# A change to a kernel

A Trainium2 kernel in Tile. Each change is traced through the code before it is run; then its result is given, and at the end why.

## The reference

~~~python
import math
import jax, jax.numpy as jnp
from jax import lax
import numpy as np
D_MODEL = 2048
BATCH = 1
SEQ = 512
DEPTH = 1
CHUNK = 64
N_META = 16
D_RWKV = 1024
RWKV_HEAD = 64
N_RWKV_HEADS = D_RWKV // RWKV_HEAD
D_DECAY_LORA = 64
D_AAA_LORA = 64
D_CONV = 1024
CONV_GROUP = 64
CONV_WIDTH = 3
RMS_EPS = 1e-6
LNX_EPS = 64e-5
RW_COLS = 4 * D_RWKV + D_DECAY_LORA + D_AAA_LORA
CV_COLS = 4 * D_CONV
IN_COLS = RW_COLS + CV_COLS
D_MIX = D_RWKV + D_CONV
kernel_name = "hymba_rwkv7_shortconv_block"
def _rmsnorm(x, g):
    xf = x.astype(jnp.float32)
    y = xf * lax.rsqrt(jnp.mean(xf * xf, axis=-1, keepdims=True) + RMS_EPS)
    return (y * g.astype(jnp.float32)).astype(x.dtype)
def _rwkv7_recurrence(r, decay, k, v, kk, b):
    bsz, L, H, N = r.shape
    xs = tuple(jnp.moveaxis(t.astype(jnp.float32), 1, 0) for t in (r, decay, k, v, kk, b))
    def step(S, inp):
        r_t, w_t, k_t, v_t, kk_t, b_t = inp
        sa = jnp.einsum('bhvk,bhk->bhv', S, kk_t)
        S = (S * w_t[:, :, None, :]
             - sa[..., None] * b_t[:, :, None, :]
             + v_t[..., None] * k_t[:, :, None, :])
        y_t = jnp.einsum('bhvk,bhk->bhv', S, r_t)
        return S, y_t
    S0 = jnp.zeros((bsz, H, N, N), jnp.float32)
    S, y_meta = lax.scan(step, S0, tuple(t[:N_META] for t in xs))
    real = tuple(t[N_META:].reshape((-1, CHUNK) + t.shape[1:]) for t in xs)
    def chunk_step(S, chunk):
        return lax.scan(step, S, chunk)
    S, y_real = lax.scan(chunk_step, S, real)
    y = jnp.concatenate([y_meta, y_real.reshape((-1,) + y_real.shape[2:])], axis=0)
    return jnp.moveaxis(y, 0, 1).astype(r.dtype)
def _causal_depthwise_conv(u, w):
    C = u.shape[-1]
    return lax.conv_general_dilated(
        u, w[:, None, :].astype(u.dtype),
        window_strides=(1,), padding=[(CONV_WIDTH - 1, 0)],
        dimension_numbers=('NWC', 'WIO', 'NWC'),
        feature_group_count=C)
def setup_inputs(seed: int = 0) -> dict:
    key = jax.random.key(seed)
    ks = jax.random.split(key, 20)
    f32 = jnp.float32
    x = jax.random.normal(ks[0], (BATCH, SEQ, D_MODEL), f32)
    meta_tokens = jax.random.normal(ks[1], (N_META, D_MODEL), f32)
    norm_in_g = 1.0 + 0.05 * jax.random.normal(ks[2], (DEPTH, D_MODEL), f32)
    w_in = jax.random.normal(ks[3], (DEPTH, D_MODEL, IN_COLS), f32) * D_MODEL ** -0.5
    mu_shift = jax.random.uniform(ks[4], (DEPTH, RW_COLS), f32)
    w0 = jax.random.uniform(ks[5], (DEPTH, D_RWKV), f32, minval=-6.0, maxval=1.0)
    w_lora_up = jax.random.normal(ks[6], (DEPTH, D_DECAY_LORA, D_RWKV), f32) * D_DECAY_LORA ** -0.5
    a0 = 0.1 * jax.random.normal(ks[7], (DEPTH, D_RWKV), f32)
    a_lora_up = jax.random.normal(ks[8], (DEPTH, D_AAA_LORA, D_RWKV), f32) * D_AAA_LORA ** -0.5
    k_k = 0.85 + 0.05 * jax.random.normal(ks[9], (DEPTH, D_RWKV), f32)
    k_a = 1.0 + 0.05 * jax.random.normal(ks[10], (DEPTH, D_RWKV), f32)
    r_k = 0.1 * jax.random.normal(ks[11], (DEPTH, N_RWKV_HEADS, RWKV_HEAD), f32)
    lnx_g = 1.0 + 0.05 * jax.random.normal(ks[12], (DEPTH, D_RWKV), f32)
    lnx_b = 0.01 * jax.random.normal(ks[13], (DEPTH, D_RWKV), f32)
    conv_w = jax.random.normal(ks[14], (DEPTH, CONV_WIDTH, D_CONV), f32) * CONV_WIDTH ** -0.5
    w_out = jax.random.normal(ks[15], (DEPTH, D_MIX, D_MODEL), f32) * D_MIX ** -0.5
    norm_f_g = 1.0 + 0.05 * jax.random.normal(ks[16], (D_MODEL,), f32)
    return {"x": x, "meta_tokens": meta_tokens, "norm_in_g": norm_in_g, "w_in": w_in,
            "mu_shift": mu_shift, "w0": w0, "w_lora_up": w_lora_up, "a0": a0,
            "a_lora_up": a_lora_up, "k_k": k_k, "k_a": k_a, "r_k": r_k,
            "lnx_g": lnx_g, "lnx_b": lnx_b, "conv_w": conv_w, "w_out": w_out,
            "norm_f_g": norm_f_g}
def reference(x, meta_tokens, norm_in_g, w_in, mu_shift, w0, w_lora_up, a0, a_lora_up,
              k_k, k_a, r_k, lnx_g, lnx_b, conv_w, w_out, norm_f_g):
    bsz = x.shape[0]
    meta = jnp.broadcast_to(meta_tokens[None].astype(x.dtype), (bsz, N_META, D_MODEL))
    h_res = jnp.concatenate([meta, x], axis=1)
    L = h_res.shape[1]
    H, N = N_RWKV_HEADS, RWKV_HEAD
    for l in range(DEPTH):
        hn = _rmsnorm(h_res, norm_in_g[l])
        P = hn @ w_in[l]
        Pr, Pc = P[..., :RW_COLS], P[..., RW_COLS:]
        prev = jnp.pad(Pr[:, :-1], ((0, 0), (1, 0), (0, 0)))
        Pr = Pr + (prev - Pr) * mu_shift[l]
        r = Pr[..., 0 * D_RWKV:1 * D_RWKV]
        k = Pr[..., 1 * D_RWKV:2 * D_RWKV]
        v = Pr[..., 2 * D_RWKV:3 * D_RWKV]
        g_r = Pr[..., 3 * D_RWKV:4 * D_RWKV]
        wl = Pr[..., 4 * D_RWKV:4 * D_RWKV + D_DECAY_LORA]
        al = Pr[..., 4 * D_RWKV + D_DECAY_LORA:]
        w_raw = -jax.nn.softplus(-(w0[l] + jnp.tanh(wl) @ w_lora_up[l])) - 0.5
        decay = jnp.exp(-jnp.exp(w_raw.astype(jnp.float32)))
        a = jax.nn.sigmoid(a0[l] + al @ a_lora_up[l])
        kk = (k * k_k[l]).reshape(bsz, L, H, N)
        kk = kk / jnp.maximum(jnp.linalg.norm(kk.astype(jnp.float32), axis=-1, keepdims=True), 1e-12).astype(kk.dtype)
        k = k * (1.0 + (a - 1.0) * k_a[l])
        rh = r.reshape(bsz, L, H, N)
        kh = k.reshape(bsz, L, H, N)
        vh = v.reshape(bsz, L, H, N)
        ah = a.reshape(bsz, L, H, N)
        y = _rwkv7_recurrence(rh, decay.reshape(bsz, L, H, N), kh, vh, kk, kk * ah)
        yf = y.astype(jnp.float32)
        mean = jnp.mean(yf, axis=-1, keepdims=True)
        var = jnp.mean(jnp.square(yf - mean), axis=-1, keepdims=True)
        yn = ((yf - mean) * lax.rsqrt(var + LNX_EPS)).reshape(bsz, L, D_RWKV)
        yn = (yn * lnx_g[l] + lnx_b[l]).astype(x.dtype)
        bonus = jnp.sum(rh * kh * r_k[l], axis=-1, keepdims=True) * vh
        y_a = (yn + bonus.reshape(bsz, L, D_RWKV)) * jax.nn.silu(g_r)
        Bg = Pc[..., 0 * D_CONV:1 * D_CONV]
        Cg = Pc[..., 1 * D_CONV:2 * D_CONV]
        hc = Pc[..., 2 * D_CONV:3 * D_CONV]
        g_c = Pc[..., 3 * D_CONV:4 * D_CONV]
        y_b = Bg * _causal_depthwise_conv(Cg * hc, conv_w[l]) * jax.nn.silu(g_c)
        mix = jnp.concatenate([y_a, y_b], axis=-1)
        h_res = h_res + mix @ w_out[l]
    out = _rmsnorm(h_res, norm_f_g)
    return out[:, N_META:]
_drawn_inputs = setup_inputs
def setup_inputs(seed=0):
    import zlib
    import numpy as np
    out = dict(_drawn_inputs(seed))
    spreads = {}
    factors = {'w_lora_up': 3.754,
     'a0': 5.063,
     'k_k': 12.272,
     'k_a': 3.761,
     'lnx_g': 3.981,
     'lnx_b': 28.445}
    for name, (base, spread) in spreads.items():
        noise = np.random.default_rng([zlib.crc32(name.encode()), seed]).standard_normal(out[name].shape)
        drawn = base * np.exp(spread * noise) if base else spread * noise
        out[name] = __import__('jax').numpy.asarray(drawn.astype(out[name].dtype))
    for name, factor in factors.items():
        out[name] = (out[name] * factor).astype(out[name].dtype)
    return out
~~~

## The kernel

This version passes the check below. Parts that the changes do not touch are left out, as marked.

~~~python
from contextlib import ExitStack, nullcontext
import numpy as np
import concourse.bass as bass
import concourse.tile as tile
from concourse import mybir
from concourse._compat import with_exitstack
F32 = mybir.dt.float32
F32R = mybir.dt.float32r
AF = mybir.ActivationFunctionType
ALU = mybir.AluOpType
AX = mybir.AxisListType
PSUM = bass.MemoryType.PSUM
# ... lines 13 to 17 left out
META = 16
# ... lines 19 to 34 left out
FW = dict(
    evac=34, start=1062, lora=2200, gram=8000, gram_b=13500, gram2=5500, misc=2000, v=2000, vt=1000, solve=39000, solve_first=42000,
    tr=3200, lev=3000, cp=4200, out=1500, begin=22800, p=2900, u=2900, s=4800, last=3700, mix=2600,
)
AHEAD, WEIGHTS = 6000, 3000
SLOT, XROW, OUT_AT = 1152, 640, 112
# ... lines 41 to 60 left out
def hymba_kernel(ctx: ExitStack, tc: tile.TileContext, xt, xtok, front, w_in, w_out, pv, lup, cst, gf, out):
# ... lines 62 to 91 left out
    def column(j):
        what = plan[j][0]
        return {"B": 0, "gc": 0, "C": 16}.get(what, 64 if what in ("k", "v", "lora") else 80)
# ... lines 95 to 105 left out
    def split_w(q, rq, eng):
        hi, lo = slot_of(q)
        nc.scalar.copy(hi, rq)
        low[q] = eng.tensor_tensor(out=lo, in0=rq, in1=hi.bitcast(F32), op=ALU.subtract).ins
        quarters[q] = (hi, lo)
# ... lines 111 to 121 left out
    cq = ph2.enter_context(tc.tile_pool(name="cq", bufs=1, side="right", reuse_waits="tile"))
# ... lines 123 to 159 left out
    def view(tag, n):
# ... lines 161 to 163 left out
        }.get(tag, [P, 2, NCH, P])
# ... lines 165 to 171 left out
    def split_x(kt, cols=slice(0, L)):
        gain = ng[:, kt : kt + 1]
        hi, lo = [real(t, kt, cols.start - META, cols.stop - META) for t in (xh, xl)]
        nc.scalar.activation(hi, raw[kt][:, cols], AF.Copy, scale=gain)
        return nc.vector.scalar_tensor_tensor(
            out=lo, in0=raw[kt][:, cols], scalar=gain, in1=hi.bitcast(F32), op0=ALU.mult, op1=ALU.subtract
# ... lines 178 to 187 left out
    def split_piece(n, a, t):
        hi, lo = quarters[2 * n]
        cols = slice(a, a + t.shape[1])
        nc.scalar.copy(hi[:, cols], t)
        nc.vector.tensor_tensor(out=lo[:, cols], in0=t, in1=hi[:, cols].bitcast(F32), op=ALU.subtract)
# ... lines 193 to 278 left out
    def steps(ps, ranges, k4, q, ks=range(4), rs_=range(2), broad=0):
        hi, lo = quarters[q]
        for r, (a, b) in enumerate(ranges):
# ... lines 282 to 286 left out
            for j, (k, n) in enumerate(order):
                kt = 4 * k4 + k
                w = slice(k * P, (k + 1) * P)
                ww, xx = ((hi, xh), (hi, xl), (lo, xh))[n]
# ... lines 291 to 346 left out
    def use_lora(ps):
# ... lines 348 to 353 left out
        for j, t in enumerate((th, al)):
            nc.scalar.copy(la[0:64, j], t)
            nc.vector.tensor_tensor(out=la[64:128, j], in0=t, in1=la[0:64, j].bitcast(F32), op=ALU.subtract)
# ... lines 357 to 359 left out
    def use(what, i, ps):
# ... lines 361 to 367 left out
        elif what in ("r", "g"):
            t = cq.tile([P, SEQ], F32, tag=f"r{i % 2}" if what == "r" else "g", name=f"{what}{i}")
            shift_real(ps, tile_of[what] + i, f"{what}{i}", t, HEAD if (what, i) == ("r", 0) else TAIL)
            if what == "g":
                gate(t, f"r{i}")
                later(14000, lambda: nc.sync.dma_start(gated[i], t))
# ... lines 374 to 401 left out
        else:
# ... lines 403 to 407 left out
            o = direct.get(8 + i, cv)
            nc.vector.scalar_tensor_tensor(out=o, in0=cv, scalar=0.5, in1=g, op0=ALU.mult, op1=ALU.mult)
            if o is cv:
                later(9000, lambda: nc.sync.dma_start(mixd[8 + i], cv))
# ... lines 412 to 438 left out
    def mains():
# ... lines 440 to 444 left out
        for k in range(4):
            for n, (ps, rg) in enumerate(four):
                if k == n == 0:
                    hi, lo = quarters[0]
                    for ww, xx, first in ((hi, xh, True), (lo, xh, False), (hi, xl, False)):
# ... lines 450 to 483 left out
    def later(ns, fn, due=False):
        pending.append((clock[0] + ns, fn, due))
        pending.sort(key=lambda e: e[0])
    def run_pending(upto, due=False):
        k = 0
        while k < len(pending) and pending[k][0] <= upto:
            if due and not pending[k][2]:
# ... lines 491 to 515 left out
    def low_rank(i, j, up, w0, name, pad):
        t = tr(name)
        nc.gpsimd.memset(t[:, META:CH], pad)
        hi, lo = up
        for a, b in ((0, 272), (272, L)):
            z = pz.tile([P, b - a], F32, tag="tz", name=f"{name}_{a}")
            nc.tensor.matmul(z, hi[:, j], la[:, j, a:b], start=True, stop=False)
            nc.tensor.matmul(z, lo[:, j], la[:, j, a:b], start=False, stop=True)
# ... lines 524 to 534 left out
        return t.rearrange("p (c s) -> p c s", s=CH)
    def lora_up(i):
        raw = cq.tile([P, 2, P], F32, tag="lur", name=f"lur{i}")
        hi = cq.tile([P, 2, P], F32R, tag="luh", name=f"luh{i}")
        lo = cq.tile([P, 2, P], F32R, tag="lul", name=f"lul{i}")
        nc.sync.dma_start(raw, lup[i])
        nc.scalar.copy(hi, raw)
        nc.vector.tensor_tensor(out=lo, in0=raw, in1=hi.bitcast(F32), op=ALU.subtract)
        return hi, lo
    def split(t, name, n):
        hi = tr(f"{name}_h", F32R)[:, 0:n]
        lo = tr(f"{name}_l", F32R)[:, 0:n]
        nc.scalar.copy(hi, t)
        nc.vector.tensor_tensor(out=lo, in0=t, in1=hi.bitcast(F32), op=ALU.subtract)
        return hi, lo
    heads = [(h, slice(64 * h, 64 * h + 64), slice(64 - 64 * h, 128 - 64 * h)) for h in range(2)]
    place = [(i % 2) * 4 + i // 2 for i in range(NPAIR)]
    dd = keep.tile([P, NCH, NPAIR], F32, name="dd")
    def spot(i, row, rows_n, c0, cn, step, o, n):
        d = opd[i]
        return bass.AP(
            tensor=d.tensor, offset=d.offset + (c0 * P + row) * OPW + o, ap=[[OPW, rows_n], [step * P * OPW, cn], [1, n]]
        )
    def stash(i, src, o, n, row=0, rows_n=P, c0=0, cn=NCH, step=1):
        nc.sync.dma_start(spot(i, row, rows_n, c0, cn, step, o, n), src)
    def behind(dst, src):
        with tc.issue_after(state["dma"]):
            nc.sync.dma_start(dst, src)
    def stash_later(ns, *a):
        later(ns, lambda: stash(*a))
    part_k, part_r, half_r = [cq.tile([P, 32], F32, name=n) for n in ("part_k", "part_r", "half_r")]
    for t in (part_k, part_r, half_r):
        nc.gpsimd.memset(t, 0.0)
    def block_sums(x, name, o):
        n = x.shape[1]
        t = tr(f"{name}_t")[:, 0:n]
        nc.vector.transpose(t, x)
        nc.vector.tensor_reduce(
            out=o[:, 0 : n // 32], in_=t.rearrange("p (b s) -> p b s", s=32), op=ALU.add, axis=AX.X
        )
        return o
    def prepare(i):
        p = i % 2
        until("k", i)
        k = got["k", i]
        ar = cq.tile([P, NCH, 2, CH], F32, tag="ar", name=f"ar{i}")
        bk = cq.tile([P, NCH, 3, CH], F32, tag="bk", name=f"bk{i}")
        e1 = cq.tile([P, NCH, CH + 1], F32, tag="e1", name=f"e1{i}")
        up = lora_up(i)
        fill(FW["start"] if i else 6700)
        tz = low_rank(i, 0, up, hv[:, 0, i : i + 1], f"tz{i}", -1.0)
        ta = low_rank(i, 1, up, hv[:, 1, i : i + 1], f"ta{i}", 0.0)
        nc.gpsimd.tensor_scalar(out=tz, in0=tz, scalar1=1.0, scalar2=None, op0=ALU.add)
        cc = tr(f"cc{i}")
        nc.vector.tensor_tensor_scan(cc, smask.rearrange("p c s -> p (c s)"), tz, 0.0, op0=ALU.mult, op1=ALU.add)
        nc.gpsimd.memset(e1[:, :, 0:1], 1.0)
        nc.scalar.activation(e1[:, :, 1 : CH + 1], c3(cc), AF.Exp, scale=ALPHA)
        e2 = tr(f"e2{i}")
        nc.scalar.activation(e2, cc, AF.Exp, scale=-ALPHA)
        te = tr(f"te{i}")
        nc.vector.scalar_tensor_tensor(out=te, in0=ta, scalar=1.0, in1=e2, op0=ALU.add, op1=ALU.mult)
        nc.vector.scalar_tensor_tensor(
            out=bk[:, :, 1], in0=c3(k), scalar=hv[:, 2, i : i + 1], in1=c3(te), op0=ALU.mult, op1=ALU.mult
        )
        nc.gpsimd.tensor_scalar(
            out=ta, in0=ta, scalar1=hv[:, 3, i : i + 1], scalar2=hv[:, 4, i : i + 1], op0=ALU.mult, op1=ALU.add
        )
        nc.vector.scalar_tensor_tensor(
            out=ar[:, :, 0], in0=c3(k), scalar=col(V_KK, i), in1=e1[:, :, 0:CH], op0=ALU.mult, op1=ALU.mult
        )
        nc.vector.tensor_tensor(out=ta, in0=ta, in1=k, op=ALU.mult)
        nc.vector.tensor_tensor(out=bk[:, :, 0], in0=c3(ta), in1=c3(e2), op=ALU.mult)
        nc.scalar.copy(bk[64:128, :, 2], bk[64:128, :, 0])
        nc.gpsimd.tensor_copy(dd[:, :, place[i]], e1[:, :, CH])
        nc.gpsimd.memset(ar[:, 0, 1], 0.0)
        until("r", i)
        r = got["r", i]
        nc.vector.tensor_tensor(
            out=ar[:, 1:NCH, 1], in0=c3(r), in1=e1[:, 1:NCH, 1 : CH + 1], op=ALU.mult
        )
# ... lines 615 to 621 stand in the diff
            for h, hs, ho in heads:
                nc.tensor.matmul(
                    z[h][:, c - c0],
                    bk[hs, c, h : h + 2, :].rearrange("p a s -> p (a s)"),
                    ar[hs, c].rearrange("p a s -> p (a s)"),
                    start=True, stop=True,
                )
        def masked(z, c0, c1):
            with ahead():
                for h in range(2):
                    state["masked"] = nc.vector.tensor_tensor(
                        out=gt[:, h, c0:c1],
                        in0=z[h],
                        in1=gmask[:, h].unsqueeze(1).to_broadcast([P, c1 - c0, P]),
                        op=ALU.mult,
                    ).ins
        za = [pz.tile([P, 4, P], F32, tag="tz", name=f"g{i}_0_{h}") for h in range(2)]
        zc = [pi.tile([P, 4, P], F32, tag=("misc", "ser")[h], name=f"g{i}_4_{h}") for h in range(2)]
        ze = [pm.tile([P, 1, P], F32, tag="main", name=f"g{i}_8_{h}") for h in range(2)]
        blocks = [(za, 0, 4), (zc, 4, 8), (ze, 8, 9)]
        if i == 2:
            blocks = blocks[2:] + blocks[:2]
        for z, a, b in blocks:
            for c in range(a, b):
                gram(z, c, a)
        for z, a, b in blocks:
            masked(z, a, b)
        sq = tr(f"sq{i}")
        nc.scalar.activation(sq, k, AF.Square, scale=col(V_KK, i))
        with tc.issue_after(state["masked"]):
            ns = block_sums(sq, f"sq{i}", part_k)
            nt = cq.tile([P, 32], F32, tag="nst", name=f"nst{i}")
            nc.vector.transpose(nt, ns)
            bs = block_sums(r, f"rk{i}", part_r)
            for a in (32, 96):
                nc.vector.tensor_copy(half_r[a - 32 : a], bs[a : a + 32])
            nc.vector.tensor_tensor(out=bs[0:96], in0=bs[0:96], in1=half_r[0:96], op=ALU.add)
            bt_ = cq.tile([P, 32], F32, tag="bst", name=f"bst{i}")
            nc.vector.transpose(bt_, bs)
# ... lines 661 to 667 stand in the diff
            run_pending(float("inf"))
        bt = cq.tile([P, NCH - 1, 2, CH // 2, 2], F32, tag="bt", name=f"bt{i}")
        nc.scalar.copy(bk[0:64, 0 : NCH - 1, 2], bk[64:128, 0 : NCH - 1, 1])
        nc.scalar.copy(bk[64:128, 0 : NCH - 1, 0], bk[0:64, 0 : NCH - 1, 1])
        for a in range(2):
            nc.vector.transpose(bt[:, :, :, :, a], bk[:, 0 : NCH - 1, 2 * a].rearrange("p c (t s) -> p c t s", t=2))
        sg = dp.tile([SCR], F32, tag="sg", name=f"sg{i}")
        sx = scr_x[i % 2]
        def rows(t, h):
            return bass.AP(tensor=t.tensor, offset=t.offset + h * 4 * NCH * BLK, ap=[[CH, CH], [4 * BLK, NCH], [1, CH]])
        for h in range(2):
            for u in range(2):
                o = 64 * h + 32 * u
                behind(
                    bass.AP(tensor=sg.tensor, offset=sg.offset + (18 * h + u) * 1024, ap=[[32, 32], [2048, NCH], [1, 32]]),
                    gt[o : o + 32, 1 - h, :, 32 * u : 32 * u + 32],
                )
        behind(sn.rearrange("(p s) -> p s", s=32), nt)
        NB = 8 * NCH
        d = cq.tile([NB, 256], F32, tag="d", name=f"d{i}").rearrange("p (s t) -> p s t", t=16)
        stash_later(1500, i, ar.rearrange("p c a s -> p c (a s)"), O_AR, 2 * CH)
        for h, hs, ho in heads:
            stash_later(9500 + 2500 * h, i, gt[:, h], O_G + P * h, P)
        nd2 = cq.tile([NB, 2, 16], F32, tag="nd2", name=f"nd2{i}")
        nd = cq.tile([NB, 16], F32, tag="nd", name=f"nd{i}")
        for u in range(2):
            behind(
                d[u : NB : 2],
                bass.AP(tensor=sg.tensor, offset=sg.offset + u * 528, ap=[[1024, 4 * NCH], [32, 16], [1, 16]]),
            )
        for h in range(2):
            behind(
                nd2[36 * h : 36 * h + 36],
                bass.AP(tensor=sn.tensor, offset=sn.offset + 2048 * (1 - h), ap=[[16, 36], [1024, 2], [1, 16]]),
            )
        y = cq.tile([NB, 256], F32, tag="y", name=f"y{i}").rearrange("p (s t) -> p s t", t=16)
        nc.gpsimd.memset(y, 0.0)
        with tc.issue_after(state["masked"]):
            nc.vector.tensor_tensor(out=nd, in0=nd2[:, 0], in1=nd2[:, 1], op=ALU.add)
        nc.vector.tensor_scalar(out=nd, in0=nd, scalar1=1e-24, scalar2=None, op0=ALU.max)
        nc.vector.reciprocal(nd, nd)
        yf = y.rearrange("p s t -> p (s t)")
        df = d.rearrange("p s t -> p (s t)")
        prod = tr(f"prod{i}")[0:NB, 0:512]
        tt = cq.tile([NB, 64], F32, tag="tt", name=f"tt{i}")
        nc.vector.tensor_copy(yf[:, 0:256:17], nd)
        nc.vector.tensor_tensor(out=tt[:, 0:8], in0=df[:, 1:256:34], in1=nd[:, 0:16:2], op=ALU.mult)
        nc.vector.tensor_tensor(out=yf[:, 1:256:34], in0=tt[:, 0:8], in1=nd[:, 1:16:2], op=ALU.mult)
        def sub(x, r0, c0, dims):
            return bass.AP(tensor=x.tensor, offset=x.offset + r0 * 16 + c0, ap=[list(x.ap[0])] + dims)
        for m in (2, 4, 8):
            n = 8 // m
            tq = tt[:, : n * m * m]
            size = dict(b=n, i=m, j=m, k=m)
            pq = prod[:, : n * m**3].rearrange("p (b i j k) -> p b i j k", **size)
            def multiply(x, y):
                if m == 2:
                    for a in range(2):
                        nc.vector.tensor_tensor(out=pq[:, :, a], in0=x(a), in1=y(a), op=ALU.mult)
                else:
                    for b in range(n):
                        nc.vector.tensor_tensor(out=pq[:, b], in0=x(b), in1=y(b), op=ALU.mult)
            def of(t, r0, c0, dims):
                if m == 2:
                    return lambda a: sub(t, r0, c0 + dims[0][0] * a, [[2 * m * 17, n]] + dims[1:])
                return lambda b: sub(t, r0 + 2 * m * b, c0 + 2 * m * b, dims)
            def inner(q):
                if m == 2:
                    return bass.AP(tensor=tq.tensor, offset=tq.offset, ap=[list(tq.ap[0]), [m * m, n], [1, m], [m, m]])
                return bass.AP(tensor=tq.tensor, offset=tq.offset + q * m * m, ap=[list(tq.ap[0]), [0, m], [1, m], [m, m]])
            multiply(of(d, 0, m, [[16, m], [0, m], [1, m]]), of(y, m, m, [[0, m], [1, m], [16, m]]))
            nc.vector.tensor_reduce(out=tq, in_=pq.rearrange("p b i j k -> p (b i j) k"), op=ALU.add, axis=AX.X)
            multiply(of(y, 0, 0, [[16, m], [0, m], [1, m]]), inner)
            nc.vector.tensor_reduce(out=sub(y, 0, m, [[2 * m * 17, n], [16, m], [1, m]]), in_=pq, op=ALU.add, axis=AX.X)
        xT = cq.tile([P, NCH, CH], F32, tag=f"xT{p}", name=f"xT{i}")
        xo = cq.tile([P, 4, CH], F32, tag=f"xo{p}", name=f"xo{i}")
        def load_inverse():
            for h in range(2):
                nc.sync.dma_start(xT[64 * h : 64 * h + 64], rows(sx, h))
                nc.sync.dma_start(
                    xo[64 - 64 * h : 128 - 64 * h],
                    bass.AP(
                        tensor=sx.tensor, offset=sx.offset + (4 + 4 * NCH * h) * BLK,
                        ap=[[CH, CH], [8 * BLK, 4], [1, CH]],
                    ),
                )
        corner = {}
        flat = [t.rearrange("p c s -> p (c s)") for t in (xT, xo)]
        def load_gram():
            for h in range(2):
                nc.sync.dma_start(
                    flat[0][64 * h : 64 * h + 64, 0:512],
                    bass.AP(tensor=sg.tensor, offset=sg.offset + (18 * h + 2) * 1024, ap=[[1024, 16], [0, 4], [1, 512]]),
                )
        def load_corner():
            for h in range(2):
                at, c = slice(64 * h, 64 * h + 64), 2 * (18 * h + 2)
                lower = y[c + 1 : c + 32 : 2].rearrange("p s t -> p (s t)")
                nc.sync.dma_start(
                    flat[1][at],
                    bass.AP(tensor=lower.tensor, offset=lower.offset, ap=[list(lower.ap[0]), [0, 4], [1, 256]]),
                )
                nc.sync.dma_start(flat[0][at, 512:576], y[c : c + 32 : 2].rearrange("p s t -> p (s t)"))
        def make_corner(r, second):
            if "w" not in corner:
                corner["w"] = tr(f"cornerw{i}")
            w = corner["w"]
            def of(t, o, dims):
                return bass.AP(tensor=t.tensor, offset=t.offset + o, ap=[list(t.ap[0])] + dims)
            right = of(flat[1], 0, [[0, 2], [16, 16], [1, 16]]) if second else of(flat[0], 16, [[0, 2], [32, 16], [1, 16]])
            left, to = (w, flat[0]) if second else (flat[0], w)
            with ahead():
                nc.vector.tensor_tensor(
                    out=of(w, 0, [[256, 2], [16, 16], [1, 16]]),
                    in0=of(left, r, [[16, 2], [1, 16], [0, 16]]), in1=right, op=ALU.mult,
                )
                nc.vector.tensor_reduce(
                    out=of(to, r, [[16, 2], [1, 16]]),
                    in_=of(w, 0, [[256, 2], [1, 16], [16, 16]]), op=ALU.add, axis=AX.X,
                )
        def store_corner():
            for h in range(2):
                nc.sync.dma_start(
                    bass.AP(
                        tensor=sx.tensor, offset=sx.offset + (36 * h + 4) * BLK + 16,
                        ap=[[2 * BLK, 16], [CH, 16], [1, 16]],
                    ),
                    flat[0][64 * h : 64 * h + 64, 512:576],
                )
        def store_blocks():
            nc.sync.dma_start(bass.AP(tensor=sx.tensor, offset=sx.offset, ap=[[BLK, 8 * NCH], [CH, 16], [1, 16]]), y)
# ... lines 799 to 806 stand in the diff
        later(begin + 2500, store_blocks, due=True)
        if p:
            corners(begin + 5000)
        else:
            state["corners"] = corners
        rest = p and i < NPAIR - 1
        for h, hs, ho in heads:
            for b in range(2):
                for t in range(2):
                    stash_later(
                        (28000 if rest else 18000 if p else 10000) + (1300 if p else 900) * (4 * h + 2 * b + t), i, bt[64 * h + 32 * b : 64 * h + 32 * b + 32, :, t].rearrange("p c s a -> p c (s a)"),
                        O_B + 64 * b, 64, 64 * h + 32 * t, 32, 0, NCH - 1,
                    )
        until("v", i)
        v = got["v", i]
        fill(FW["v"])
        vs = cq.tile([P, NCH, CH], F32, tag="vs", name=f"vs{i}")
        nc.vector.transpose(vs.rearrange("p c s -> p (c s)"), v)
        for b in range(4):
            for t in range(2):
                stash_later(
                    (38000 if rest else 26000 if p else 14000) + (1300 if p else 1000) * (2 * b + t), i, vs[32 * b : 32 * b + 32, :, 32 * t : 32 * t + 32],
                    O_UV + CH * (1 - b // 2) + 32 * (b % 2), 32,
                    64 * (1 - b // 2) + 32 * t, 32,
                )
        fill(FW["vt"])
        def load_bonus():
            for h, hs, ho in heads:
                nc.sync.dma_start(
                    r[hs], bass.AP(tensor=bn.tensor, offset=bn.offset + 2048 * (1 - h), ap=[[0, CH], [1, SEQ]])
                )
        later(3000, load_bonus)
        later(7500, lambda: nc.vector.tensor_tensor(out=r, in0=r, in1=v[:, CH:LP], op=ALU.mult))
        later(16500, lambda: nc.sync.dma_start(rbd[i], r))
        return dict(gt=gt, xT=xT, xo=xo, i=i)
    def invert(two):
        first = two[0]["i"]
        both = range(2)
        fill(FW["solve"] + 2400 * (first == 2) if first else FW["solve_first"] + 1100)
        run_pending(float("inf"), due=True)
        def wide(name):
            return tr(name)[:, 0 : 8 * CH].rearrange("p (q k s) -> p q k s", q=2, s=CH)
        quads = [(h, slice(64 * h, 64 * h + 32), slice(64 * h + 32, 64 * h + 64)) for h in range(2)]
        other = [slice(96, 128), slice(32, 64)]
        xn = [tr(f"xm{t['i']}") for t in two]
        with ahead():
            for q in both:
                state["turned"] = nc.vector.transpose(
                    xn[q][:, CH:LP], two[q]["xT"][:, 1:NCH].rearrange("p c s -> p (c s)")
                ).ins
        fill(FW["tr"])
        z = [pz.tile([P, 2, 4, 32], F32, tag="tz", name=f"t2{first}_{e}") for e in range(2)]
        for q in both:
            for k in range(4):
                for e, c in ((0, 2 * k + 2), (1, 2 * k + 1)):
                    for h, lo, hi in quads:
                        nc.tensor.matmul(
                            z[e][other[h] if e else hi, q, k], two[q]["gt"][lo, 1 - h, c, 32:CH],
                            xn[q][lo, c * CH : c * CH + 32], start=True, stop=True,
                        )
        ts_ = [wide(f"tm{first}_{e}") for e in range(2)]
        with ahead():
            for e in range(2):
                for h, lo, hi in quads:
                    nc.scalar.copy(ts_[e][hi, :, :, 0:32], z[e][hi])
        fill(FW["lev"])
        z = [pz.tile([P, 2, 4, 32], F32, tag="tz", name=f"z2{first}_{e}") for e in range(2)]
        for q in both:
            xT, xo = two[q]["xT"], two[q]["xo"]
            for k in range(4):
                for h, lo, hi in quads:
                    nc.tensor.matmul(
                        z[0][lo, q, k], ts_[0][hi, q, k, 0:32], xT[hi, 2 * k + 2, 32:CH], start=True, stop=True
                    )
                for h, lo, hi in quads:
                    nc.tensor.matmul(
                        z[1][lo, q, k], ts_[1][other[h], q, k, 0:32], xo[other[h], k, 32:CH], start=True, stop=True
                    )
        with ahead():
            for q in both:
                for e in range(2):
                    for h, lo, hi in quads:
                        nc.vector.tensor_copy(two[q]["xT"][lo, 2 - e : NCH : 2, 32:CH], z[e][lo, q])
# ... lines 890 to 894 left out
        later(5500, put_inverse)
        fill(FW["out"] if first < NPAIR - 2 else FW["begin"])
# ... lines 897 to 988 left out
    def norm(ch, z, ya, c):
# ... lines 990 to 1016 left out
        later(10500, put)
# ... lines 1018 to 1028 left out
            direct[j] = mix[j // 4][:, j % 4]
    pt = ExitStack()
    gp = pt.enter_context(tc.tile_pool(name="gp", bufs=1, side="right", reuse_waits="tile"))
    parts = {}
    HT = SEQ // 2
    T0, T1 = slice(0, HT), slice(HT, SEQ)
    def split_mix(j):
        n = HT if j < NPAIR else SEQ
        parts[j] = [pp.tile([P, n], F32R, name=f"m{a}{j}") for a in range(2)]
        mh, ml = parts[j]
        raw = mix[j // 4][:, j % 4]
        if j < NPAIR:
            rb = gp.tile([P, SEQ], F32, tag="rb", name=f"rb{j}", bufs=3)
            gg = gp.tile([P, SEQ], F32, tag="gg", name=f"gg{j}", bufs=3)
            nc.sync.dma_start(rb, rbd[j])
            nc.sync.dma_start(gg, gated[j])
            for h, hs, ho in heads:
                o = ((1 - h if place[j] >= 4 else h) * NPAIR + place[j]) * CH
                nc.sync.dma_start(raw[hs], yd[o : o + CH])
            for x, w, z, o in ((raw, 0, rb, ALU.mult), (raw, 1, gg, ALU.add)):
                nc.vector.scalar_tensor_tensor(
                    out=raw, in0=x, scalar=hl[:, w, j : j + 1], in1=z, op0=o, op1=(ALU.add, ALU.mult)[w]
                )
        elif j not in direct:
            nc.sync.dma_start(raw, mixd[j])
        nc.scalar.copy(mh, raw[:, 0:n])
        nc.vector.tensor_tensor(out=ml, in0=raw[:, 0:n], in1=mh.bitcast(F32), op=ALU.subtract)
    forms = {"S3": (0, T1), "S5": (0, T0), "S1": (2, T1), "S4": (2, T0)}
    def quarter(k, tk, q):
        return mix[2 * k + q][:, :, tk]
    def sums(q, which=range(4)):
        a11, a21, a12, a22 = quarter(0, T0, q), quarter(0, T1, q), quarter(1, T0, q), quarter(1, T1, q)
        for n in which:
            if n < 2:
                o, x = ((a22, a22), (a21, a11))[n]
                nc.vector.tensor_tensor(out=o, in0=x, in1=a21, op=ALU.subtract)
            else:
                o, x = ((a11, a22), (a12, a11))[n - 2]
                nc.vector.scalar_tensor_tensor(out=o, in0=x, scalar=-1.0, in1=o, op0=ALU.mult, op1=ALU.subtract)
    for j in range(NPAIR, NPAIR + 4):
        split_mix(j)
        fill(FW["last"])
    run_pending(float("inf"))
    for j in range(NPAIR):
        split_mix(j)
        fill(FW["mix"])
    sums(0)
    pt.close()
    px = ctx.enter_context(tc.tile_pool(name="px", bufs=1, side="right", reuse_waits="tile"))
    def new_chain(half, g):
        return (px if g < 3 else pw).tile([P, 1024], F32, tag=f"X{g}", name=f"x{half}{g}")
    chain.update({g: new_chain(0, g) for g in range(3)})
    for j in range(NPAIR + 4, KT):
        while ("gc", j - NPAIR) not in ready:
            step()
        run_pending(float("inf"))
        split_mix(j)
    def rows_of(half, k, col, g):
        return w_out[2 * half + col, 4 * k + g]
    def request(half, k, col, g):
        t = wp.tile([P, 1024], F32, tag="raw", name=f"wo{half}{k}{col}{g}", bufs=3)
        state["dma"] = nc.sync.dma_start(t, rows_of(half, k, col, g)).ins
        straight[half, k, col, g] = t
    for _ in flow:
        pass
    prefetch(len(stream))
    straight = {}
    request(0, 0, 0, 3)
    ph1.close()
    pw = ctx.enter_context(tc.tile_pool(name="pw", bufs=1, reuse_waits="tile"))
    po = ctx.enter_context(tc.tile_pool(name="po", bufs=8, space=PSUM, reuse_waits="tile"))
    ssq = pw.tile([P, 92], F32, name="ssq")[:, 0:20].rearrange("p (a b) -> p a b", b=5)
    fv = pw.tile([P, 4, 3], F32, name="fv")
    sform = {
        (f, q): [pw.tile([P, 4, HT], F32R, tag=f"{f}{q}{a}", name=f"{f}{q}{a}") for a in range(2)]
        for q in range(2) for f in forms
    }
    xa = [pw.tile([P, 1024], F32, name=f"xa{t}") for t in range(4)]
    def split_form(f, q):
        k, tk = forms[f]
# ... lines 1109 to 1115 stand in the diff
    units = [(0, prod, g) for prod in ("M1", "M2") for g in range(4)] + block(0)
    units += [(0, "P4", 0), (0, "P4", 1), (0, "P4", 2), (1, "M1", 0), (0, "P4", 3)]
    units += [(1, "M1", g) for g in range(1, 4)] + block(1) + [(1, prod, g) for prod in ("P4", "M2") for g in range(4)]
    U = {unit: u for u, unit in enumerate(units)}
    right = {}
    def left(prod, jj, part, s):
        w = LEFT[prod]
        tk = slice(s * P, (s + 1) * P)
        if isinstance(w, str):
            return sform[w, jj // 4][part][:, jj % 4, tk]
        if w == 0:
            return parts[jj][part][:, tk]
        return parts[NPAIR + jj][part][:, w][:, tk]
    def begin_chain(half, g):
        if half or g == 3:
            chain[g] = new_chain(half, g)
        nc.sync.dma_start(chain[g], rows_of(half, 0, 0, g))
    def add_by_transfer(half, k, col, g):
        nc.gpsimd.dma_start(chain[g], rows_of(half, k, col, g), accum_op=ALU.add)
    def add(t, *block):
        x, y = straight[block], t()
        nc.vector.tensor_tensor(out=y, in0=y, in1=x, op=ALU.add)
    def split_unit(unit, t, home=None):
        for q in range(2):
            rq = t()[:, q * 512 : (q + 1) * 512]
            if home is None:
                hi, lo = slot(f"o{U[unit]}_{q}", OUT_AT)
            else:
                hi, lo = home[q]
            nc.scalar.copy(hi, rq)
            nc.vector.tensor_tensor(out=lo, in0=rq, in1=hi.bitcast(F32), op=ALU.subtract)
            right[unit, q] = (hi, lo)
    def here(t, n):
        return xa[t][:, n * 512 : (n + 1) * 512] if n < 2 else xb[n - 2][:, t]
    def onto(t, n, ps, op):
        h = here(t, n)
        nc.vector.tensor_tensor(out=h, in0=h, in1=ps, op=op)
    def squares(t, n, part=None):
        o = slice(0, 512) if part is None else slice(256 * part, 256 * part + 256)
        sq = pw.tile([P, 512], F32, tag="sqj", name=f"sqj{n}_{t}_{part}")
        j = (0, 1, 3, 2)[n] + (part or 0)
        nc.scalar.activation(sq[:, o], here(t, n)[:, o], AF.Square, scale=DM**-0.5, accum_out=ssq[:, t, j : j + 1])
    def gain(t, n, eng, o=slice(0, 512)):
        h = here(t, n)[:, o]
        eng.tensor_tensor(out=h, in0=h, in1=gfb[:, n * 512 : (n + 1) * 512][:, o], op=ALU.mult)
    def product(unit, bank, s_):
        half, prod, g = unit
        for s in s_:
            for q in range(2):
                jj = 2 * g + q
                hi, lo = right[unit, q]
                for n, (m, w) in enumerate(((0, hi), (0, lo), (1, hi))):
                    nc.tensor.matmul(
                        bank[s], left(prod, jj, m, s), w, start=(jj == 0 and n == 0), stop=(jj == 7 and n == 2)
                    )
    shared = []
    def close(half, prod, z):
        n = 2 * half
        if prod == "M1":
            shared[:] = [pw.tile([P, 512], F32, tag=f"sh{s}", name=f"sh{half}{s}") for s in range(2)]
        for s in range(2):
            d, p, t = shared[s], z[s], 2 + s
            if prod == "M1":
                nc.scalar.copy(d, p)
                onto(s, n, p, ALU.add)
            elif prod == "P5":
                onto(t, n + 1, p, ALU.subtract)
                onto(s, n + 1, p, ALU.subtract)
            elif prod == "M7":
                onto(t, n + 1, p, ALU.subtract)
                onto(t, n, p, ALU.add)
            elif prod == "M3":
                onto(s, n + 1, p, ALU.subtract)
            elif prod == "Q6":
                nc.vector.tensor_tensor(out=d, in0=d, in1=p, op=ALU.add)
                for r, c, op in ((t, n, ALU.add), (t, n + 1, ALU.subtract), (s, n + 1, ALU.subtract)):
                    onto(r, c, d, op)
                squares(t, n + 1)
                squares(s, n + 1)
            elif prod == "P4":
# ... lines 1196 to 1278 left out
    for u, unit in enumerate(units):
# ... lines 1280 to 1287 left out
        if g == 3:
            at(u + LATE.get(prod, 1), close, half, prod, z[prod])
# ... lines 1290 to 1331 left out
    with tc.manual_schedule(engines={mybir.EngineType.DVE, mybir.EngineType.Activation, mybir.EngineType.Pool}):
# ... lines 1333 to 1349 left out
        for part in range(2):
            cols = slice(256 * part, 256 * part + 256)
            for jj in range(8):
                hi, lo = right[(1, "M2", jj // 2), jj % 2]
                for n, (m, w) in enumerate(((0, hi), (0, lo), (1, hi))):
# ... lines 1355 to 1420 left out
~~~

## The check

Each version is built for the chip and then run in the instruction-level simulator with its race detector on. The run must end, and the outputs must be finite and agree with the reference within bounds. A version can fail by a data race, a semaphore race, a deadlock, NaN or inf, wrong values, a read of memory that it has not written, or a refusal by the build. The simulator fills memory that was never written with NaN and refuses most reads of bytes that still belong to an earlier tile. Tile gives a tile its slot at its first write; tiles of one tag take their slots in the order in which the code first writes them, while other ready work may be reordered; a deadlock over slots is found when the kernel is built.

## Change 1, to the kernel above

~~~diff
--- before.py
+++ after.py
@@ -615,7 +615,7 @@
         nc.vector.scalar_tensor_tensor(
             out=r, in0=r, scalar=hv[:, 5, i : i + 1], in1=ta[:, CH:LP], op0=ALU.mult, op1=ALU.mult
         )
-        shift = {0: 2000, 1: 2500, 3: 6000}.get(i, 0)
+        shift = {0: 2000, 1: 2500, 3: 6000, 4: 1500, 6: 700}.get(i, 0)
         fill(FW["gram_b" if p else "gram"] + shift)
         gt = cq.tile([P, 2, NCH, P], F32, tag=f"gt{p}", name=f"gt{i}")
         def gram(z, c, c0):
@@ -661,7 +661,7 @@
         if p:
             state.pop("corners")(500)
         sn, bn = [dp.tile([P * 32], F32, tag=n, name=f"{n}{i}") for n in ("sn", "bn")]
-        later(9500, lambda: nc.sync.dma_start(bn.rearrange("(p s) -> p s", s=32), bt_))
+        later(11000, lambda: nc.sync.dma_start(bn.rearrange("(p s) -> p s", s=32), bt_))
         fill(FW["gram2"] - shift + 1700 * (i == 1) + 2000 * (i == 3))
         fill(FW["misc"])
         if not p:
@@ -799,8 +799,9 @@
         def corners(begin):
             for j in range(4):
                 later(begin + 2000 * j, lambda j=j: make_corner(512 + 32 * (j // 2), j % 2 == 1), due=True)
-            later(begin + 9000, store_corner, due=True)
-            later(begin + 9000 + 3000, load_inverse, due=True)
+            span = 12500 if i in (1, 3) else 9000
+            later(begin + span, store_corner, due=True)
+            later(begin + span + 3000, load_inverse, due=True)
         begin = 13000 if p else 13000
         later(9000 if p else 16000, load_gram, due=True)
         later(begin, load_corner, due=True)
@@ -1109,7 +1110,7 @@
         x = mix[k + q][:, :, tk]
         hi, lo = sform[f, q]
         nc.scalar.copy(hi, x)
-        nc.vector.tensor_tensor(out=lo, in0=x, in1=hi.bitcast(F32), op=ALU.subtract)
+        nc.gpsimd.tensor_tensor(out=lo, in0=x, in1=hi.bitcast(F32), op=ALU.subtract)
     LEFT = {"M1": 0, "M2": T0, "M7": "S3", "Q6": "S5", "P5": "S1", "P4": T1, "M3": "S4"}
     def block(half):
         return [(half, prod, g) for g in range(4) for prod in ("P5", "M7", "M3", "Q6")]
~~~

### Trace

1. Hunks in order.
- H1: `shift` gains `4: 1500, 6: 700`; it feeds `fill(FW["gram_b" if p else "gram"] + shift)` and `fill(FW["gram2"] - shift + ...)`. No tile, bank or shape.
- H2: the store `bt_` → `bn` is queued at 11000 instead of 9500. Touches SBUF tag `bst` and DRAM tag `bn`.
- H3: for i = 1, 3 `store_corner` and `load_inverse` are queued 3500 later. Touches `sx`, `xT{p}`, `xo{p}`.
- H4: the subtract in `split_form` moves from VectorE to GpSimd; out `lo` is F32R, inputs `mix` and `hi`.

2. Mechanism. `later` records `clock[0] + ns`; `run_pending` calls entries once the limit passes. Delays therefore set the order in which instructions are traced, and Tile draws dependencies from that order. A reader traced before its writer reads unwritten or old bytes. The body of `fill` is left out; its arguments are taken as clock advances.

3. H1. For i = 4: gram fill 9500, gram2 fill 4000; for i = 6: 8700 and 4800. Both positive, the sums unchanged. Entries queued between the two fills (`bn` store; odd-i corners, untouched here) see 1500 or 700 less clock before the end of `prepare`. This compounds with H2.

4. H2. Writer: `later(11000, ... dma_start(bn..., bt_))` at clock T. Reader: `later(3000, load_bonus)`. Can `load_bonus` be traced first?
- Even i (0, 2, 4, 6): `if not p: run_pending(float("inf"))` follows the `misc` fill and flushes the store before `load_bonus` is even queued. This closes the H1 compounding too.
- Odd i: fills after T are gram2 term + 2000 (misc) + 2000 (v) + 1000 (vt), then + 3000.
 - i = 1: 5500 − 2500 + 1700 = 4700; load at T + 12700, after 11000.
 - i = 5, 7: 5500; load at T + 13500, after 11000.
 - i = 3: 5500 − 6000 + 2000 = 1500; load at T + 9500 nominally.

5. i = 3 against the passing code. With 9500 the store and load would tie at T + 9500, and the stable `pending.sort` keeps the store first. With 11000 the nominal order flips: the load at 9500 would come before the store at 11000. What can add clock between T and `load_bonus`: `until("v", i)`, and any overshoot of `fill`, which advances in whole steps if it emits matmul units. Those bodies are left out. The margin required is 1500 in total over four fills and one `until`.

6. Is an exact tie a tuned constant? The term `2000 * (i == 3)` brings the nominal sum to exactly 9500, which fits a value set to keep that order, but fits a timing adjustment as well. If `fill` carries a running target so that overshoot is repaid, the clock tracks the nominal sum and the flip stands, unless `until("v", 3)` steps the stream. `fill(FW["v"])` of 2000 right after `until("v", i)` shows v is expected to have just been produced there, since the transpose of `v` needs slack; so `until` may step. Not decidable from the printed lines; the printed arithmetic alone gives the flip.

7. Consequence of a flip: `load_bonus` reads `bn.offset + 2048 * (1 - h)`, 512 elements, of `bn3` before its first write. `bn3` has no writer other than this store, so it is a read of unwritten memory.

8. H3. `corners` closes over its own i. For i = 1: `corners(begin + 5000)`, begin 18000: `store_corner` at +30500, `load_inverse` at +33500. The last `make_corner` is at +24000 and `store_blocks` at +15500, both earlier. All carry `due=True`, and `invert` runs `run_pending(float("inf"), due=True)` in sorted order before the transpose of `xT`. Even-i closures keep 9000. The next use of `scr_x[1]` and `xT1` comes after that `invert`. Order is preserved.

9. H4. Both operands are SBUF (`mix`, `sform` from `pw`), so the PSUM ban on GpSimd is not met. `split_w` takes `eng` with an F32R `lo`, but its callers are left out; the Trainium skill does not say whether GpSimd may write float32r. `hi` comes from ScalarE, a cross-engine edge. Pool is among the engines of `tc.manual_schedule`; whether the calls sit there is left out. Each Q7 core reads its own partitions. Neighbours on Pool are the `add_by_transfer` DMAs, on other tiles.

10. Weighing. H1 and H3 close. H4 carries a modest risk of refusal. H2 at i = 3 moves from a nominal tie to a 1500 deficit: on the printed constants `load_bonus` is traced before the only write of `bn3`. Only unseen clock advance in `until("v", 3)` or `fill` would rescue it. The forecast is a read of unwritten memory, with a pass as the close alternative.

Verdict before the run: it reads memory that it has not written, or goes out of bounds (chance of passing: 42 in 100).

### Result

The version produced NaN or inf.

~~~text
NonfiniteError: bn3_3557 has 32768 nan elements, 100%
~~~

## Trying a fix

Steps 5 and 7 found it: `bn3` is the i = 3 tile, and 32768 = 64 × 512 is one half's `load_bonus` read, 100% unwritten. The repair must trace the store first; 9500 for i = 3 alone restores that tie, while every other pair keeps 11000.

~~~diff
--- before.py
+++ after.py
@@ -662,5 +662,5 @@
             state.pop("corners")(500)
         sn, bn = [dp.tile([P * 32], F32, tag=n, name=f"{n}{i}") for n in ("sn", "bn")]
-        later(11000, lambda: nc.sync.dma_start(bn.rearrange("(p s) -> p s", s=32), bt_))
+        later(9500 if i == 3 else 11000, lambda: nc.sync.dma_start(bn.rearrange("(p s) -> p s", s=32), bt_))
         fill(FW["gram2"] - shift + 1700 * (i == 1) + 2000 * (i == 3))
         fill(FW["misc"])
~~~

For i = 3 the store comes before the load again, as in the passing kernel. Odd pairs 1, 5 and 7 keep nominal margins of 1700, 2500 and 2500, and even pairs flush the store. No space or tile is added. The remaining risk is a later fault hidden so far, chiefly the GpSimd subtract with its F32R output, or the delayed corner stores. A pass is likelier than not. Chance of passing: 77 in 100.

The patched version passed the check.

The run confirms that the store first at i = 3 removes the NaN; it does not test H1, H3 or H4 alone, and the patched version was not run on a chip. The patch restores the order, so Tile can make the load depend on the store, as in the passing kernel. It gives up the 1500 delay of H2 at that index. On the printed constants the margin there is zero, so the order hangs on the tie and the stable sort unless the left-out bodies of `fill` and `until` add clock.

## Why change 1 failed

The deciding rule comes from the code: `later` sorts entries by `clock[0] + ns`, so the delays fix the trace order, and Tile can draw no dependency on a write traced after its read. Before the change, the store's shorter delay and its earlier place in the queue protected the load at i = 3.

A chip would be harmed too (not run): the load would copy unwritten bytes into `r`, which is multiplied by `v[:, CH:LP]` and stored to `rbd[3]`.

The trace in hindsight. The forecast was right about the failure and its mechanism, but the check reported NaN, not the class that the verdict named. Steps 4 and 5 decided it and hold. Steps 2, 5 and 6 rested on the left-out bodies of `fill` and `until`; the runs bear out the nominal arithmetic as far as it matters: for i = 3 the load is queued at no less than 9500 and under 11000 after T. Step 7 named unwritten memory; the message shows unwritten memory, read as NaN. Step 9 rested on left-out callers; the patched version keeps the GpSimd subtract, so the build accepts it, which settles nothing about the chip. It also keeps the `shift` and `span` changes of steps 3 and 8.

To carry over. When a delay or a clock advance changes around a deferred store in a kernel that orders its tracing by a software clock, add up the clock advances to each reader of that buffer for every loop index, special-cased terms and flushes included, and check that the store is still traced first.
